# A change to a kernel

A Trainium2 kernel in raw Bass for eight cores. Each change is traced through the code before it is run; then its result is given, and at the end why.

## The inputs

From the reference program:

~~~python
D_MODEL = 1024
BATCH = 8
SEQ = 2048
DEPTH = 4
DEC_BATCH = 128
DEC_SEQ = 4
PAST_LEN = 16384
PAGE_SIZE = 128
N_MIXERS = 2
N_CONV = (DEPTH + 1) // 2
N_POOL = DEPTH // 2
CONV_W = 3
POOL_WINDOWS = (2, 4, 8, 16)
N_POOL_GROUPS = len(POOL_WINDOWS)
POOL_GROUP = D_MODEL // N_POOL_GROUPS
POOL_HIST = max(POOL_WINDOWS) - 1
D_FF = 2816
N_NORMS = 6
EPS = 1e-6
kernel_name = "macaron_conv_pool_hybrid_step"
def setup_inputs(seed: int = 0) -> dict:
    key = jax.random.key(seed)
    ks = jax.random.split(key, 14)
    f32 = jnp.float32
    nrm = lambda k, shape, sc: jax.random.normal(k, shape, f32) * sc
    return {
        "x_prompt": nrm(ks[0], (BATCH, SEQ, D_MODEL), 1.0),
        "x_sample": nrm(ks[1], (DEC_BATCH, DEC_SEQ, D_MODEL), 1.0),
        "state_conv": nrm(ks[2], (N_CONV, DEC_BATCH, CONV_W - 1, D_MODEL), 1.0),
        "state_pool": nrm(ks[3], (N_POOL, DEC_BATCH, POOL_HIST, D_MODEL), 1.0),
        "norm_gains": 1.0 + nrm(ks[4], (DEPTH, N_NORMS, D_MODEL), 0.1),
        "ffn_w_gate": nrm(ks[5], (DEPTH, 2, D_MODEL, D_FF), D_MODEL ** -0.5),
        "ffn_w_up": nrm(ks[6], (DEPTH, 2, D_MODEL, D_FF), D_MODEL ** -0.5),
        "ffn_w_down": nrm(ks[7], (DEPTH, 2, D_FF, D_MODEL), D_FF ** -0.5),
        "conv_w_in": nrm(ks[8], (N_CONV, D_MODEL, 3 * D_MODEL), D_MODEL ** -0.5),
        "conv_kernel": nrm(ks[9], (N_CONV, CONV_W, D_MODEL), CONV_W ** -0.5),
        "conv_w_out": nrm(ks[10], (N_CONV, D_MODEL, D_MODEL), D_MODEL ** -0.5),
        "pool_w_group": nrm(ks[11], (N_POOL, N_POOL_GROUPS, POOL_GROUP, POOL_GROUP), POOL_GROUP ** -0.5),
        "pool_scale": 1.0 + nrm(ks[12], (N_POOL, D_MODEL), 0.1),
    }
~~~

## The kernel

This version passes the check below. Parts that the changes do not touch are left out, as marked.

~~~python
import heapq
import numpy as np
import concourse.bass as bass
import concourse.mybir as mybir
from concourse.bass_utils import run_bass_kernel_spmd
F32 = mybir.dt.float32
BF16 = mybir.dt.bfloat16
AF = mybir.ActivationFunctionType
ALU = mybir.AluOpType
AX = mybir.AxisListType
D = 1024
NCH = 8
NFC = 22
G0 = 16
NPR = 1024
NSS = 8
NTOK = 1056
TS = 352
NTILE = 3
NPASS = 2
PAD = 16
ACW = PAD + TS
EPS = 1e-6
# ... lines 24 to 32 stand in the diff
def c_act(n, sb=False):
    return 0.172 + 0.000833 * n + (0.022 if sb else 0.0)
# ... lines 35 to 41 stand in the diff
class Sched:
    def __init__(self, nc):
        self.nc = nc
        self.ops = []
        self.lastw = {}
        self.readers = {}
        self.sem = {n: nc.alloc_semaphore("s_" + n) for n in ("pe", "act", "dve", "pool")}
# ... lines 49 to 62 left out
    def op(self, eng, fns, cost, reads=(), writes=(), vts=(), prio=0, margin=0.0, dma=None, nbytes=0,
           tbl=None, final=False, wvt=False):
        o = Op()
        o.idx = len(self.ops)
        o.eng = eng
        o.fns = fns if isinstance(fns, list) else [fns]
        o.cost = cost
        o.prio = (prio, o.idx)
        o.margin = margin
        o.tbl = tbl
        o.final = final
        o.dma = (self.dma_sem(dma), nbytes) if dma else None
        deps = {}
        def dep(d, kind):
            if d is not None and d is not o:
                if deps.get(d.idx, "war") == "war":
                    deps[d.idx] = kind
        for r in reads:
            dep(self.lastw.get(r), "raw")
        for w in writes:
            dep(self.lastw.get(w), "waw")
            for q in self.readers.get(w, ()):
                dep(q, "war")
        for r in reads:
            self.readers.setdefault(r, []).append(o)
        for w in writes:
            self.lastw[w] = o
            self.readers[w] = []
        o.valloc = []
        o.vuse = list(vts)
        for v in vts:
            if not self.vt_ops[v]:
# ... lines 95 to 101 stand in the diff
        o.ndep = len(deps)
        for d in deps:
            self.ops[d].succ.append(o)
        o.ready = 0.0
        o.end = None
        o.bank = None
        self.ops.append(o)
# ... lines 109 to 121 left out
    def deadlines(self):
# ... lines 123 to 128 left out
        for o in reversed(self.glob):
            d = due.get(o.idx, t + 50.0)
            end = d + o.cost
            for q in o.succ:
                end = min(end, late[q.idx] - (0.0 if q.eng == o.eng else LAT[o.eng]) - q.margin)
            for i in self.after.get(o.idx, ()):
                end = min(end, late[i] - LAT[o.eng])
# ... lines 136 to 151 left out
    def run(self):
# ... lines 153 to 157 left out
        self.after = {}
# ... lines 159 to 182 left out
        while done < n:
            best = None
            for e in engs:
# ... lines 186 to 191 left out
                while a:
                    pr, i = a[0]
                    o = ops[i]
                    if o.valloc:
# ... lines 196 to 199 left out
                        st = max(free[e], max(banks[b]["t"] for b in bk))
                    else:
                        st = free[e]
# ... lines 203 to 235 left out
            st, e, i, ina = best
# ... lines 237 to 351 left out
    def emit(self, streams, finals):
# ... lines 353 to 355 left out
        class FirstWait:
# ... lines 357 to 359 left out
            def __getattr__(self, name):
# ... lines 361 to 363 left out
                def g(*a, **k):
                    ins = attr(*a, **k)
                    if self._pend is not None and hasattr(ins, "_wait_ge"):
                        s_, v_ = self._pend
                        self._pend = None
                        ins._wait_ge(s_, v_)
# ... lines 370 to 380 left out
        with nc.Block() as block:
# ... lines 382 to 394 left out
            def _(h):
                replay("sp", h)
                for s, v in finals.items():
                    h.wait_ge(sem(s), v)
def build_program():
    nc = bass.Bass("TRN2", target_bir_lowering=False)
    S = Sched(nc)
    TW = NCH * TS
    x_in = nc.dram_tensor("x_in", [NPASS, NTILE, 128, TW], F32, kind="ExternalInput").ap()
    sconv = nc.dram_tensor("sconv", [2, NPASS, 128, NCH * 16], F32, kind="ExternalInput").ap()
    spool = nc.dram_tensor("spool", [2, NPASS, 128, NCH * NSS * 19], F32, kind="ExternalInput").ap()
# ... lines 406 to 410 left out
    params_d = nc.dram_tensor("params", [128, 256], F32, kind="ExternalInput").ap()
    y_o = nc.dram_tensor("y_o", [NPASS, NTILE, 128, TW], F32, kind="ExternalOutput").ap()
    cs_p = nc.dram_tensor("cs_p", [2, 128, NCH * 2], F32, kind="ExternalOutput").ap()
    cs_s = nc.dram_tensor("cs_s", [2, NPASS, 128, NCH * 16], F32, kind="ExternalOutput").ap()
    ps_p = nc.dram_tensor("ps_p", [2, 128, NCH * PAD], F32, kind="ExternalOutput").ap()
    ps_s = nc.dram_tensor("ps_s", [2, NPASS, 128, NCH * NSS * 19], F32, kind="ExternalOutput").ap()
    sb = nc.alloc_sbuf_tensor
    x = [sb(f"x{t}", [128, NCH, TS], F32) for t in range(NTILE)]
    h = [sb(f"h{t}", [128, NCH, TS], BF16) for t in range(NTILE)]
    accb = [sb(f"acc{t}", [128, NCH, ACW], F32) for t in range(NTILE + 1)]
# ... lines 421 to 427 stand in the diff
        return f, w, [("h", t, c) if own else ("sqp", c) for c in range(NCH)]
# ... lines 429 to 435 stand in the diff
    tiny = sb("tiny", [128, 1], F32)
    invc = sb("invc", [128, 4, PAD], F32)
    chist = sb("chist", [128, NCH, 16], F32)
    csamp = sb("csamp", [128, NCH, 16], F32)
    convh = sb("convh", [128, 2, NCH, 2], F32)
    poolh = sb("poolh", [128, 2, NCH, PAD], F32)
    pinit = sb("pinit", [128, 4], F32)
    tmpf = sb("tmpf", [128, 2, PAD], F32)
    wins = sb("wins", [128, 2, 64], F32)
    SCR = 2368
    scr = sb("scr", [128, SCR], F32)
# ... lines 447 to 449 left out
    SPW = NCH * NSS * 19
    winb = [scr[:, SPW + i * 368:SPW + (i + 1) * 368] for i in range(3)]
    CONV_KEYS = [("z", i, k) for i in range(3) for k in ("h", "m", "s", "sh")] + [("tb", i) for i in range(3)]
    POOL_KEYS = ["S0", "S1"] + [("win", i) for i in range(3)]
    banks = [nc.alloc_psum_tensor(f"ps{i}", [128, 512], F32) for i in range(NBANK)]
    def B(v):
        return banks[S.vbank[v]]
# ... lines 457 to 463 stand in the diff
             writes=[("x", 0, c) for c in (2 * i, 2 * i + 1)], dma=f"xs{i}", nbytes=2 * TS * 512, prio=-3)
    S.op("dve", lambda v: v.memset(ones_bf[:], 1.0), 0.2, writes=["ones"])
    S.op("dve", lambda v: v.memset(epst[:], EPS), 0.1, writes=["eps"])
    S.op("dve", lambda v: v.memset(convh[:], 0.0), 0.1, writes=[("convh", 0), ("convh", 1)])
    S.op("dve", lambda v: v.memset(poolh[:], 0.0), 0.3, writes=[("poolh", 0), ("poolh", 1)])
    for g in range(4):
        w = 2 << g
        S.op("pool", lambda v, g=g, w=w: v.memset(invc[:, g, :], 1.0 / w), 0.1, writes=[("invc", g)], prio=-3)
        for i in range(min(w - 1, 15)):
            S.op("pool", lambda v, g=g, i=i: v.memset(invc[:, g, i:i + 1], 1.0 / (i + 1)), 0.1, writes=[("invc", g)], prio=-3)
    gv = params[:, 0:192].rearrange("p (l n c) -> p l n c", l=NLAYER, n=6)
    for n in (1, 5):
# ... lines 476 to 484 stand in the diff
        st["ru"] = (u0 + n) % RG
        k = min(n, RG - u0)
        for i, u, k in ((0, u0, k), (k, 0, n - k)):
            if k:
                S.op("pool", lambda g_, i=i, u=u, k=k: g_.dma_start(out=ring[:, u:u + k, :].rearrange("p a b -> p (a b)"),
                                                                    in_=src[:, i * 256:(i + k) * 256]),
                     0.55, reads=st["behind"], writes=[("ru", u + a) for a in range(k)], dma=f"ring{st['ld'] % 28}", nbytes=k * 65536, prio=-1)
                st["ld"] += 1
# ... lines 493 to 496 left out
    def rk(units, b0, b1):
        return [("ru", u) for u in units[b0 // 2:(b1 + 1) // 2]]
    def role(a, new):
        ks = {"acc": [("acc", a, c) for c in range(NCH)] + [("ah", a)], "g0": [("g0", a, jj) for jj in range(G0)],
              "gc": [("gc", a, u, c) for u in range(2) for c in range(NCH)]}
        S.claim(ks[new], [k for r in ks if r != new for k in ks[r]])
    def piece(n, f, reads, v, vts):
        for b0 in range(0, n, PIECE):
            b1 = min(n, b0 + PIECE)
            def fo(pe, b0=b0, b1=b1):
                for b in range(b0, b1):
                    mm = f(pe, b, b == 0, b == n - 1)
# ... lines 509 to 520 stand in the diff
        def ones_mm(src, lo, hi, first, last, ks):
            def f(pe):
                for c in range(lo, hi):
                    mm = pe.matmul(B(v)[:, 0:TS], lhsT=ones_bf[:], rhs=src[:, c, :], start=(first and c == lo), stop=(last and c == hi - 1))
                return mm
            S.op("pe", f, (hi - lo) * MM, reads=["ones"] + ks, vts=[v], prio=P_STAT, margin=0.6)
        def add(dst, i0, i1, n, reads, writes):
            S.op("dve", lambda v_: v_.tensor_tensor(out=dst, in0=room[:, i0:i0 + n, :], in1=room[:, i1:i1 + n, :], op=ALU.add),
                 c_dve(n * TS), reads=reads, writes=writes, prio=P_CH, margin=0.1)
        if m == 8:
            for c0 in range(0, NCH, step):
                cs = list(range(c0, c0 + step))
# ... lines 533 to 539 stand in the diff
            add(room[:, 0:2, :], 0, 2, 2, fk(0, 4), fk(0, 2))
            srcs(range(4, 6), room[:, 2:4, :], [fk(2, 3), fk(3, 4)])
            add(room[:, 0:2, :], 0, 2, 2, fk(0, 4), fk(0, 2))
            srcs(range(6, 8), room[:, 2:4, :], [fk(2, 3), fk(3, 4)])
            if m == 2:
                add(sqs[q][:], 0, 2, 2, fk(0, 4), qk)
            else:
                add(room[:, 0:2, :], 0, 2, 2, fk(0, 4), fk(0, 2))
                add(sqs[q][:, 0:1, :], 0, 1, 1, fk(0, 2), qk)
            ones_mm(sqs[q], 0, m, True, True, qk)
        stat_finish(t, v)
    def sq_wide(t, src, key, off):
        def s(cs, out, oks):
            c0, n = cs[0], len(cs)
            S.op("act", lambda a: a.activation(out=out[:, 0:n, :], in_=src[:, c0:c0 + n, off:off + TS], func=AF.Square),
                 c_act(n * TS, True), reads=[(key, t, c) for c in cs], writes=sum(oks[0:n], []), prio=P_CH, margin=0.1)
        return s
    def bank_out(t, dc, v, gain, out, oks, sqscale=None, fin=False):
# ... lines 558 to 564 stand in the diff
        S.op("act", lambda a: a.activation(out=accb[a_][:, dc, PAD:ACW], in_=B(v)[:, 0:TS], func=AF.Copy, scale=params[:, gain:gain + 1]),
# ... lines 566 to 584 stand in the diff
        for hf in range(2):
            o = 4 * hf
            ak = [("acc", a_, o + i) for i in range(4)]
            xk = [("x", t, o + i) for i in range(4)]
            S.op("dve", lambda v, o=o: v.tensor_tensor(out=A[:, o:o + 4, PAD:ACW], in0=A[:, o:o + 4, PAD:ACW], in1=r4, op=ALU.mult),
                 c_dve(4 * TS), reads=ak + [("rr", b)], writes=ak, prio=P_CH, margin=0.1)
            S.op("dve", lambda v, o=o: v.tensor_tensor(out=x[t][:, o:o + 4, :], in0=x[t][:, o:o + 4, :],
# ... lines 592 to 598 stand in the diff
        for o, n in ((0, 3), (3, 3), (6, 2)):
            rn = bass.AP(rr[b][:].tensor, rr[b][:].offset, [list(rr[b][:].ap[0]), [0, n], [1, TS]])
            ak = [("acc", a_, o + i) for i in range(n)]
            xk = [("x", t, o + i) for i in range(n)]
            S.op("dve", lambda v, o=o, n=n, rn=rn: v.tensor_tensor(out=A[:, o:o + n, PAD:ACW], in0=A[:, o:o + n, PAD:ACW], in1=rn, op=ALU.mult),
                 c_dve(n * TS), reads=ak + [("rr", b)] + order, writes=ak, prio=P_CH)
            S.op("dve", lambda v, o=o, n=n: v.tensor_tensor(out=x[t][:, o:o + n, :], in0=x[t][:, o:o + n, :], in1=A[:, o:o + n, PAD:ACW], op=ALU.add),
                 c_dve(n * TS), reads=ak + xk, writes=xk, prio=P_CH)
            order = xk
            S.op("sp", lambda e, o=o, n=n: e.dma_start(out=y_o[p, t][:, o * TS:(o + n) * TS],
                                                       in_=x[t][:, o:o + n, :].rearrange("p a b -> p (a b)")), 0.06,
                 reads=xk, dma=f"yl{o}", nbytes=n * TS * 512, final=True)
    later = []
    def gview(t, u, jj):
        a_ = cur[t]
        if jj < G0:
            return accw[a_][:, jj * TS:(jj + 1) * TS], ("g0", a_, jj)
        return gt[u][:, jj - G0, :], ("g", u, jj - G0)
    def ffn_ab(t, u, jj, slot, k1=False):
        q = st["q"] % 3
        st["q"] += 1
        va, vb = S.vt(), S.vt()
        for v, o in ((va, 0), (vb, 8)):
            def fa(pe, v=v, o=o):
                for k in range(NCH):
                    mm = pe.matmul(B(v)[:, 0:TS], lhsT=blk(slot, o + k), rhs=h[t][:, k, :],
                                   start=(k == 0), stop=(k == NCH - 1))
                return mm
            if k1:
# ... lines 628 to 634 stand in the diff
             c_act(TS), writes=[("sa", q)], vts=[va], prio=P_EV, tbl="silu")
        gv_, gk = gview(t, u, jj)
        S.op("dve", lambda v_: v_.tensor_tensor(out=gv_, in0=B(vb)[:, 0:TS], in1=sa[q][:], op=ALU.mult),
             c_dve(TS), reads=[("sa", q)], writes=[gk], vts=[vb], prio=P_EV)
    def ffn_down(t, u, gains, wds, m, fin):
        gs = [gview(t, u, jj) for jj in range(NFC)]
        cur[t], cur[NTILE] = cur[NTILE], cur[t]
        role(cur[t], "acc")
        def half(cs, out, oks):
            for i, dc in enumerate(cs):
                v = S.vt()
                def f1(pe, b, s_, e_, v=v, dc=dc):
                    return pe.matmul(B(v)[:, 0:TS], lhsT=blk(wds[dc], b), rhs=gs[b][0], start=s_, stop=e_)
                piece(NFC, f1, lambda b0, b1, dc=dc: [g[1] for g in gs[b0:b1]] + rk(wds[dc], b0, b1), v, [v])
                bank_out(t, dc, v, gains + dc, out[:, i, :], oks[i], fin=fin)
        norm_stats(t, half, m, step=1 if fin else 4)
# ... lines 651 to 653 left out
    NWARM = 34
    def first_half():
        S.op("act", lambda a: a.activation(out=tiny[:], in_=epst[:], func=AF.Ln), 0.2, reads=["eps"], writes=["tiny"], prio=-3, tbl="lnexp")
        wv = S.vt()
        for i in range(NWARM):
            def wf(pe):
                for _ in range(4):
# ... lines 661 to 671 stand in the diff
                ffn_ab(0, 0, k, slots[k], k == 0)
            if k >= LEAD:
                ffn_ab(1, 0, k - LEAD, slots[k - LEAD], k == LEAD)
        for jj in range(G0):
            ffn_ab(2, 0, jj, slots[jj])
    def ffn(f, finish, m, first=False, extra=None):
        l, n = f // 2, 1 + 4 * (f % 2)
        if first:
            first_half()
            st["ord"] = 1
        else:
            slots = [load_ab(f, jj) for jj in range(G0)]
# ... lines 684 to 690 stand in the diff
        wds = [load_w(wd[f, dc], NFC // 2) for dc in range(NCH)]
        if extra is not None:
            extra()
        for t in range(NTILE):
            u = st["u"] % 2
            st["u"] += 1
            for jj in range(G0, NFC):
                ffn_ab(t, u, jj, slots[jj - G0])
            fin = f == 2 * NLAYER - 1 and m(t) == 8
            if fin:
                S.op("act", lambda a: a.activation(out=tiny[:], in_=epst[:], func=AF.Ln), 0.2, reads=["eps", ("sa", (st["q"] - 1) % 3)],
                     writes=["tiny"], prio=P_EV, tbl="lnexp")
            ffn_down(t, u, gcol(l, n, 0), wds, m(t), fin)
            while later:
                later.pop(0)()
            finish(t)
    def s6(ap):
        return ap.rearrange("p (s k) -> p s k", k=6)
    def s4(ap):
        return ap.rearrange("p (s k) -> p s k", k=4)
    def conv_tile(j, p, t, slots, wos, finish):
        last = p == NPASS - 1
        kcol = lambda k, c: 192 + (j * 3 + k) * 8 + c
        u = st["u"] % 2
        st["u"] += 1
        smp = t == NTILE - 1
        npr = NPR - 2 * TS if smp else TS
        W = npr + (48 if smp else 0)
        sp_ = cur[NTILE]
        def gc(c):
            return accw[sp_][:, (u * NCH + c) * TS:(u * NCH + c + 1) * TS]
        for c in range(NCH):
            iz = st["z"] % 3
            st["z"] += 1
            q = st["q"] % 3
            st["q"] += 1
# ... lines 727 to 744 left out
            if smp:
# ... lines 746 to 748 left out
                S.op("pool", lambda g_, z=z, c=c, npr=npr: g_.tensor_copy(
                    out=s6(z[:, 2 + npr:2 + npr + 48])[:, :, 0:2], in_=chist[:, c, :].rearrange("p (s k) -> p s k", k=2)),
                    0.2, reads=["chist"], writes=[("z", iz, "sh")], prio=P_EV)
                S.op("pool", lambda g_, z=z, c=c, npr=npr: g_.tensor_copy(
                    out=csamp[:, c, :].rearrange("p (s k) -> p s k", k=2), in_=s6(z[:, 2 + npr:2 + npr + 48])[:, :, 4:6]),
                    0.2, reads=zk, writes=[("csamp", c)], prio=P_EV)
            S.op("pool", lambda g_, z=z, c=c, npr=npr: g_.tensor_copy(out=convh[:, j, c, :], in_=z[:, npr:npr + 2]), 0.2,
                 reads=zk, writes=[("convh", j, c)], prio=P_EV)
            k0, k1, k2 = kcol(0, c), kcol(1, c), kcol(2, c)
            S.op("act", lambda a, z=z, t_=t_, W=W, k0=k0: a.activation(out=t_[:, 0:W], in_=z[:, 0:W], func=AF.Copy,
                                                                    scale=params[:, k0:k0 + 1]), c_act(W, True) + 0.09,
                 reads=zk + ["params"], writes=[("tb", iz)], prio=P_EV)
            for kk, off in ((k1, 1), (k2, 2)):
                S.op("dve", lambda v_, z=z, t_=t_, W=W, kk=kk, off=off: v_.scalar_tensor_tensor(
                    out=t_[:, 0:W], in0=z[:, off:off + W], scalar=params[:, kk:kk + 1], in1=t_[:, 0:W],
                    op0=ALU.mult, op1=ALU.add), c_dve(W), reads=zk + [("tb", iz)], writes=[("tb", iz)], prio=P_EV)
            S.op("dve", lambda v_, t_=t_, vb=vb, npr=npr, u=u, c=c: v_.tensor_tensor(
                out=gc(c)[:, 0:npr], in0=B(vb)[:, 0:npr], in1=t_[:, 0:npr], op=ALU.mult), c_dve(npr),
                reads=[("tb", iz)], writes=[("gc", sp_, u, c)], vts=[vb], prio=P_EV)
            if smp:
                S.op("dve", lambda v_, t_=t_, vb=vb, npr=npr, u=u, c=c: v_.tensor_tensor(
                    out=s4(gc(c)[:, npr:TS]), in0=s4(B(vb)[:, npr:TS]), in1=s6(t_[:, npr + 2:npr + 50])[:, :, 0:4], op=ALU.mult),
                    0.2, reads=[("tb", iz)], writes=[("gc", sp_, u, c)], vts=[vb], prio=P_EV)
        if smp:
            S.op("sp", lambda e: e.dma_start(out=cs_s[j, p], in_=csamp[:].rearrange("p a b -> p (a b)")), 0.06,
                 reads=[("csamp", c) for c in range(NCH)], dma="cs_s", nbytes=65536, final=True)
            if last:
                S.op("sp", lambda e: e.dma_start(out=cs_p[j], in_=convh[:, j].rearrange("p a b -> p (a b)")), 0.06,
                     reads=[("convh", j, c) for c in range(NCH)], dma="cs_p", nbytes=8192, final=True)
        def half(cs, out, oks):
            for i, dc in enumerate(cs):
                v = S.vt()
                def fw(pe, v=v, dc=dc):
                    for cc in range(NCH):
                        mm = pe.matmul(B(v)[:, 0:TS], lhsT=blk(wos[dc], cc), rhs=gc(cc),
                                       start=(cc == 0), stop=(cc == NCH - 1))
                    return mm
                gk = [("gc", sp_, u, cc) for cc in range(NCH)]
                S.op("pe", fw, NCH * MM, reads=gk + rk(wos[dc], 0, 8), vts=[v])
                bank_out(t, dc, v, gcol(2 * j, 3, dc), out[:, i, :], oks[i])
        norm_stats(t, half, M1)
        finish(t)
    def conv_mixer(l, p, finish):
# ... lines 792 to 798 stand in the diff
        role(cur[NTILE], "gc")
        for t in range(NTILE):
            conv_tile(j, p, t, slots, wos, finish)
    def pool_prep(l, p):
        j = l // 2
        S.claim(POOL_KEYS, CONV_KEYS)
        S.op("sp", lambda e: e.dma_start(out=scr[:, 0:SPW], in_=spool[j, p]), 0.06,
             writes=["S0", "S1"],
             dma="spool", nbytes=SPW * 512)
    def pool_tile(l, p, t, wpool, finish):
        j = l // 2
        last = p == NPASS - 1
        smp = t == NTILE - 1
        npr = NPR - 2 * TS if smp else TS
        a_ = cur[t]
        A = accb[a_]
        Sv = scr[:, 0:SPW].rearrange("p (a b) -> p a b", b=19)
        S.op("act", lambda a: a.activation(out=A[:, :, 0:PAD], in_=poolh[:, j], func=AF.Copy), 0.35,
             reads=[("poolh", j)], writes=[("ah", a_)], prio=P_CH)
        S.op("act", lambda a: a.activation(out=poolh[:, j], in_=A[:, :, npr:npr + PAD], func=AF.Copy), 0.35,
             reads=[("acc", a_, c) for c in range(NCH)], writes=[("poolh", j)], prio=P_CH)
        if smp:
            S.op("act", lambda a: a.activation(
                out=scr[:, 0:SPW].rearrange("p (c s k) -> p c s k", c=NCH, k=19)[:, :, :, 15:19],
                in_=A[:, :, PAD + npr:ACW].rearrange("p c (s k) -> p c s k", k=4), func=AF.Copy),
                 0.5, reads=[("acc", a_, c) for c in range(NCH)] + ["S0"], writes=["S1"], prio=P_CH)
            S.op("sp", lambda e: e.dma_start(out=ps_s[j, p], in_=scr[:, 0:SPW]), 0.06, reads=["S0", "S1"], dma="ps_s",
                 nbytes=SPW * 512, final=True)
            if last:
                S.op("sp", lambda e: e.dma_start(out=ps_p[j], in_=poolh[:, j].rearrange("p a b -> p (a b)")), 0.06,
                     reads=[("poolh", j)], dma="ps_p", nbytes=65536, final=True)
        for g in range(4):
            w = 2 << g
            if g >= 2:
                S.op("dve", lambda v_, g=g, w=w: v_.tensor_reduce(out=pinit[:, 2 * g - 4:2 * g - 2], in_=A[:, 2 * g:2 * g + 2, PAD - w:PAD],
# ... lines 834 to 847 stand in the diff
                    w2 = winb[k2_]
                    S.op("pool", lambda v_, w2=w2, c=c: v_.tensor_tensor(out=w2[:, 0:npr + 2], in0=A[:, c, PAD - 2:PAD + npr],
                                                                         in1=A[:, c, PAD - 3:PAD - 1 + npr], op=ALU.add),
                         c_pool(npr), reads=uk, writes=[("win", k2_)], prio=P_CH)
                    S.op("pool", lambda v_, w2=w2, win=win: v_.tensor_tensor(out=win[:, 0:npr], in0=w2[:, 2:2 + npr],
                                                                             in1=w2[:, 0:npr], op=ALU.add),
                         c_pool(npr), reads=[("win", k2_)], writes=[("win", k)], prio=P_CH)
                else:
# ... lines 856 to 862 stand in the diff
                    out=h[t][:, c, o0:npr], in0=win[:, o0:npr], scalar=1.0 / w, in1=A[:, c, PAD + o0:PAD + npr],
                    op0=ALU.mult, op1=ALU.subtract), c_dve(npr), reads=uk + [("win", k)], writes=[("h", t, c)],
                    prio=P_CH, margin=0.1)
                if first:
                    S.op("dve", lambda v_, win=win, g=g, c=c: v_.tensor_tensor(out=tmpf[:, c % 2, :], in0=win[:, 0:PAD], in1=invc[:, g, :], op=ALU.mult),
                         0.2, reads=[("win", k), ("invc", g)], writes=[("tmpf", c % 2)], prio=P_CH)
                    S.op("dve", lambda v_, c=c: v_.tensor_tensor(out=h[t][:, c, 0:PAD], in0=tmpf[:, c % 2, :], in1=A[:, c, PAD:2 * PAD], op=ALU.subtract),
                         0.2, reads=[("tmpf", c % 2)] + uk, writes=[("h", t, c)], prio=P_CH)
            if smp:
                a0 = scr[:, g * 2 * NSS * 19:(g + 1) * 2 * NSS * 19]
                S.op("dve", lambda v_, g=g, w=w, a0=a0: v_.tensor_reduce(
                    out=wins[:, g % 2, :].rearrange("p (a b) -> p a b", b=4), in_=win_view(a0, w), axis=AX.X, op=ALU.add),
# ... lines 875 to 880 stand in the diff
                        reads=[("wins", g % 2), "S0", "S1"], writes=[("h", t, c)], prio=P_CH)
        def half(cs, out, oks):
            for i, dc in enumerate(cs):
                v = S.vt()
                g = dc // 2
                def fp(pe, v=v, dc=dc, g=g):
                    for cc in range(2):
                        o_ = (g * 2 + cc) * 2 + dc % 2
                        mm = pe.matmul(B(v)[:, 0:TS], lhsT=blk(wpool, o_), rhs=h[t][:, 2 * g + cc, :], start=(cc == 0), stop=(cc == 1))
# ... lines 890 to 897 stand in the diff
        return bass.AP(base.tensor, base.offset, [list(base.ap[0]), [19, 2 * NSS], [1, 4], [1, w]])
    def load_x(p, t, eng, parts, behind=(), prio=-2):
        n = NCH // parts
        for i in range(parts):
            S.op(eng, lambda e, i=i: e.dma_start(out=x[t][:, n * i:n * i + n, :].rearrange("p a b -> p (a b)"),
                                                 in_=x_in[p, t][:, n * i * TS:(i + 1) * n * TS]), 0.55 if eng == "pool" else 0.06, reads=behind,
                 writes=[("x", t, c) for c in range(n * i, n * i + n)], dma=f"x{eng}{t}{i}", nbytes=n * TS * 512, prio=(prio if behind else -1) if eng == "pool" else 0)
    def store_y(p, t):
        for hf in range(2):
            S.op("sp", lambda e, hf=hf: e.dma_start(out=y_o[p, t][:, hf * 4 * TS:(hf + 1) * 4 * TS],
                                                    in_=x[t][:, 4 * hf:4 * hf + 4, :].rearrange("p a b -> p (a b)")), 0.06,
                 reads=[("x", t, c) for c in range(4 * hf, 4 * hf + 4)], dma=f"y{t}{hf}", nbytes=4 * TS * 512, final=True)
    for p in range(NPASS):
        for l in range(NLAYER):
            conv = l % 2 == 0
            if not conv:
                pool_prep(l, p)
# ... lines 915 to 926 stand in the diff
                    return
                postnorm(t)
                if l + 1 < NLAYER:
                    prenorm(l + 1, 0, t, M1)
                else:
                    store_y(p, t)
# ... lines 933 to 939 stand in the diff
                conv_mixer(l, p, fin2)
            last = p == NPASS - 1 and l == NLAYER - 1
            ffn(2 * l + 1, fin3, lambda t, last=last: 8 if last and t == NTILE - 1 else M1)
    S.plan(PLAN)
    S.finish()
    nc._sched = S
# ... lines 946 to 966 left out
def make_inputs(x_prompt, x_sample, state_conv, state_pool, norm_gains, ffn_w_gate, ffn_w_up, ffn_w_down,
# ... lines 968 to 971 left out
    shared["params"] = build_params(f(norm_gains), f(conv_kernel), f(pool_scale))
    in_maps = []
    for i in range(N_CORES):
        xin = np.empty((NPASS, NTILE, 128, NCH, TS), np.float32)
        sc = np.empty((2, NPASS, 128, NCH, NSS, 2), np.float32)
        sp = np.zeros((2, NPASS, 128, NCH, NSS, 19), np.float32)
        for p in range(NPASS):
            b0 = i * 16 + p * NSS
            tok = np.concatenate([x_prompt[i, p * NPR:(p + 1) * NPR], x_sample[b0:b0 + NSS].reshape(NSS * 4, D)], 0)
# ... lines 981 to 1014 left out
~~~

## The check

Each version is built for the chip and then run in the instruction-level simulator with its race detector on. The run must end, and the outputs must be finite and agree with the reference within bounds. A version can fail by a data race, a semaphore race, a deadlock, NaN or inf, wrong values, a read of memory that it has not written, or a refusal by the build. The simulator fills memory that was never written with NaN and refuses most reads of bytes that still belong to an earlier tile.

## Change 1, to the kernel above

~~~diff
--- before.py
+++ after.py
@@ -24,9 +24,12 @@
 N_CORES = 8
 PLAN = 4
 PIECE = 11
-M1, MP1, MP2, MP3, MP4 = 1, 8, 8, 8, 1
+M1 = 1
+MP = ((1, 1, 1), (8, 8, 8), (1, 1, 1), (1, 1, 8))
+WIDE = ((0, 1, 0), (0, 1, 0))
+COPY = (0, 0, 0)
 NLAYER = 4
-RG = 150
+RG = 149
 NBANK = 8
 LAT = {"pe": 0.22, "act": 0.10, "dve": 0.10, "pool": 0.12, "sp": 0.05}
 MM = 0.1490
@@ -35,7 +38,7 @@
 def c_dve(n):
     return 0.150 + 0.001042 * n
 def c_pool(n):
-    return 0.190 + 0.00217 * n
+    return 0.200 + 0.0023 * n
 class Op:
     __slots__ = ("eng", "fns", "cost", "prio", "deps", "succ", "ndep", "ready", "end", "dma", "valloc",
                  "vuse", "bank", "margin", "tbl", "tok", "final", "idx", "clock", "deps0", "key")
@@ -95,7 +98,8 @@
                 o.valloc.append(v)
             else:
                 for q in self.vt_ops[v]:
-                    dep(q, "raw" if q.eng == "pe" or wvt else "war")
+                    if wvt or q.eng == "pe":
+                        dep(q, "raw")
             self.vt_ops[v].append(o)
         o.deps = deps
         o.succ = []
@@ -421,7 +425,7 @@
     accw = [a[:].rearrange("p a b -> p (a b)").bitcast(BF16) for a in accb]
     cur = list(range(NTILE)) + [NTILE]
     sqp = sb("sqp", [128, 4, TS], F32)
-    sqs = [sb(f"sqs{i}", [128, 2, TS], BF16) for i in range(2)]
+    sqs = [sb(f"sqs{i}", [128, 1, TS], BF16) for i in range(3)]
     def sq_room(t, own):
         f = h[t][:].rearrange("p a b -> p (a b)").bitcast(F32).rearrange("p (a b) -> p a b", b=TS) if own else sqp[:]
         w = h[t][:] if own else sqp[:].rearrange("p a b -> p (a b)").bitcast(BF16).rearrange("p (a b) -> p a b", b=TS)
@@ -429,7 +433,7 @@
     gt = [sb(f"gt{i}", [128, NFC - G0, TS], BF16) for i in range(2)]
     ring = sb("ring", [128, RG, 256], BF16)
     sa = [sb(f"sa{i}", [128, TS], F32) for i in range(3)]
-    rr = [sb(f"rr{i}", [128, TS], F32) for i in range(2)]
+    rr = [sb(f"rr{i}", [128, TS], F32) for i in range(NTILE)]
     params = sb("params_sb", [128, 272], F32)
     ones_bf = sb("ones_bf", [128, 128], BF16)
     epst = sb("epst", [128, 1], F32)
@@ -457,7 +461,7 @@
     def gcol(l, n, c):
         return (l * 6 + n) * 8 + c
     P_STAT, P_EV, P_CH = -2, 0, 1
-    S.op("sp", lambda e: e.dma_start(out=params[:, 0:256], in_=params_d), 0.43, writes=["params0"], dma="params", nbytes=131072)
+    S.op("sp", lambda e: e.dma_start(out=params[:, 0:256], in_=params_d), 0.43, writes=["params0"], dma="params", nbytes=131072, prio=-4)
     for i in range(4):
         S.op("sp", lambda e, i=i: e.dma_start(out=x[0][:, 2 * i:2 * i + 2, :].rearrange("p a b -> p (a b)"),
                                               in_=x_in[0, 0][:, 2 * i * TS:(2 * i + 2) * TS]), 0.43,
@@ -476,9 +480,11 @@
         S.op("dve", lambda v, n=n: v.tensor_scalar(out=gv[:, :, n, :], in0=gv[:, :, n, :], scalar1=0.5, scalar2=None, op0=ALU.mult),
              0.2, reads=["params0"], writes=["params"])
     for j in range(2):
+        S.op("dve", lambda v, j=j: v.tensor_scalar(out=params[:, 240 + j * 8:242 + j * 8], in0=params[:, 240 + j * 8:242 + j * 8], scalar1=0.5,
+                                                   scalar2=None, op0=ALU.mult), 0.1, reads=["params0"], writes=["params"])
         S.op("dve", lambda v, j=j: v.tensor_tensor(out=params[:, 256 + j * 8:264 + j * 8], in0=params[:, 240 + j * 8:248 + j * 8],
-                                                   in1=gv[:, 2 * j + 1, 3, :], op=ALU.mult), 0.2, reads=["params0"], writes=["params"])
-    st = {"ru": 0, "ld": 0, "q": 0, "u": 0, "z": 0, "w": 0, "sqs": 0, "behind": [("x", 0, 2)], "ord": 1}
+                                                   in1=gv[:, 2 * j + 1, 3, :], op=ALU.mult), 0.2, reads=["params", "params0"], writes=["params"])
+    st = {"ru": 0, "ld": 0, "q": 0, "u": 0, "z": 0, "w": 0, "sqs": 0, "behind": [("invc", g) for g in range(4)], "ord": 1}
     def load_w(src, n):
         u0 = st["ru"]
         units = [(u0 + i) % RG for i in range(n)]
@@ -509,12 +515,12 @@
                 return mm
             S.op("pe", fo, (b1 - b0) * MM, reads=reads(b0, b1), vts=[v])
     def stat_finish(t, v):
-        b = t % 2
+        b = t
         S.op("act", [lambda a: a.activation(out=B(v)[:, 0:TS], in_=B(v)[:, 0:TS], func=AF.Ln, scale=1.0 / D, bias=epst[:, 0:1]),
                      lambda a: a.activation(out=rr[b][:], in_=B(v)[:, 0:TS], func=AF.Exp, scale=-0.5)],
              2 * c_act(TS) + 0.15, reads=["eps"], writes=[("rr", b)], vts=[v], prio=P_CH, margin=0.2, tbl="lnexp", wvt=True)
     def norm_stats(t, srcs, m, own=True, step=4):
-        b = t % 2
+        b = t
         v = S.vt(stat=True)
         room, room8, keys = sq_room(t, own)
         fk = lambda lo, hi: keys[2 * lo:2 * hi]
@@ -533,7 +539,7 @@
                 srcs(cs, room8[:, c0:c0 + step, :], [[keys[c]] for c in cs])
                 ones_mm(room8, c0, c0 + step, c0 == 0, c0 + step == NCH, [keys[c] for c in cs])
         else:
-            q = st["sqs"] % 2
+            q = st["sqs"] % 3
             st["sqs"] += 1
             qk = [("sqs", q)]
             srcs(range(4), room, [fk(i, i + 1) for i in range(4)])
@@ -558,7 +564,8 @@
         sc = dict(scale=params[:, sqscale:sqscale + 1]) if sqscale is not None else {}
         a_ = cur[t]
         if fin:
-            S.op("act", lambda a: a.activation(out=out, in_=B(v)[:, 0:TS], func=AF.Square), c_act(TS), writes=oks, vts=[v], prio=P_EV)
+            S.op("act", lambda a: a.activation(out=out, in_=B(v)[:, 0:TS], func=AF.Square, **sc), c_act(TS) + (0.09 if sc else 0.0),
+                 reads=["params"] if sc else [], writes=oks, vts=[v], prio=P_EV)
             S.op("dve", lambda d: d.tensor_scalar(out=accb[a_][:, dc, PAD:ACW], in0=B(v)[:, 0:TS], scalar1=params[:, gain:gain + 1], scalar2=None,
                                                   op0=ALU.mult), c_dve(TS), reads=["params"], writes=[("acc", a_, dc)], vts=[v], prio=P_EV)
             return
@@ -566,19 +573,31 @@
              c_act(TS) + 0.09, reads=["params"], writes=[("acc", a_, dc)], vts=[v], prio=P_EV)
         S.op("act", lambda a: a.activation(out=out, in_=B(v)[:, 0:TS], func=AF.Square, **sc),
              c_act(TS) + (0.09 if sc else 0.0), reads=["params"], writes=oks, vts=[v], prio=P_EV)
-    def prenorm(l, n, t, m, to_u=False, step=4):
-        b = t % 2
+    def prenorm(l, n, t, m, to_u=False, step=4, wide=False):
+        b = t
         norm_stats(t, sq_wide(t, x[t], "x", 0), m, step=step)
         a_ = cur[t]
+        if wide:
+            for c in range(NCH):
+                g = gcol(l, n, c)
+                S.op("act", lambda a, c=c, g=g: a.activation(out=accb[a_][:, c, PAD:ACW], in_=x[t][:, c, :], func=AF.Copy, scale=params[:, g:g + 1]),
+                     c_act(TS, True) + 0.07, reads=["params", ("x", t, c)], writes=[("acc", a_, c)], prio=P_CH, margin=0.1)
+            r4 = bass.AP(rr[b][:].tensor, rr[b][:].offset, [list(rr[b][:].ap[0]), [0, 4], [1, TS]])
+            for o in (0, 4):
+                dst = accb[a_][:, o:o + 4, PAD:ACW] if to_u else h[t][:, o:o + 4, :]
+                S.op("dve", lambda v, o=o, dst=dst: v.tensor_tensor(out=dst, in0=accb[a_][:, o:o + 4, PAD:ACW], in1=r4, op=ALU.mult),
+                     c_dve(4 * TS), reads=[("acc", a_, c) for c in range(o, o + 4)] + [("rr", b)],
+                     writes=[("acc", a_, c) if to_u else ("h", t, c) for c in range(o, o + 4)], prio=P_CH, margin=0.1)
+            return
         for c in range(NCH):
             g = gcol(l, n, c)
             dst = accb[a_][:, c, PAD:ACW] if to_u else h[t][:, c, :]
             S.op("dve", lambda v, c=c, g=g, dst=dst: v.scalar_tensor_tensor(
                 out=dst, in0=x[t][:, c, :], scalar=params[:, g:g + 1], in1=rr[b][:], op0=ALU.mult, op1=ALU.mult),
-                c_dve(TS) + 0.02, reads=[("x", t, c), ("rr", b), "params"], writes=[("acc", a_, c) if to_u else ("h", t, c)],
+                c_dve(TS) + (0.18 if to_u else 0.06), reads=[("x", t, c), ("rr", b), "params"], writes=[("acc", a_, c) if to_u else ("h", t, c)],
                 prio=P_CH, margin=0.1)
     def postnorm(t):
-        b = t % 2
+        b = t
         a_ = cur[t]
         A = accb[a_]
         r4 = bass.AP(rr[b][:].tensor, rr[b][:].offset, [list(rr[b][:].ap[0]), [0, 4], [1, TS]])
@@ -592,7 +611,7 @@
                                                        in1=A[:, o:o + 4, PAD:ACW], op=ALU.add),
                  c_dve(4 * TS), reads=ak + xk, writes=xk, prio=P_CH, margin=0.1)
     def last_out(p, t):
-        b = t % 2
+        b = t
         a_ = cur[t]
         A = accb[a_]
         order = []
@@ -628,7 +647,7 @@
                 for k in range(NCH):
                     S.op("pe", lambda pe, v=v, o=o, k=k: pe.matmul(B(v)[:, 0:TS], lhsT=blk(slot, o + k), rhs=h[t][:, k, :],
                                                                    start=(k == 0), stop=(k == NCH - 1)),
-                         MM, reads=[("h", t, k)] + rk(slot, o + k, o + k + 1), vts=[v])
+                         MM, reads=[("h", t, k)] + rk(slot, o + k, o + k + 1), writes=["main_order"] if st["ord"] else [], vts=[v])
                 continue
             S.op("pe", fa, NCH * MM, reads=[("h", t, k) for k in range(NCH)] + rk(slot, o, o + 8), writes=["main_order"] if st["ord"] else [], vts=[v])
         S.op("act", lambda a: a.activation(out=sa[q][:], in_=B(va)[:, 0:TS], func=AF.Silu),
@@ -661,11 +680,11 @@
                     mm = pe.matmul(B(wv)[:, 0:128], lhsT=ones_bf[:], rhs=ones_bf[:], start=True, stop=True)
                 return mm
             S.op("pe", wf, 0.36, reads=["ones"], vts=[wv], prio=20)
-        load_x(0, 1, "pool", 4, [("x", 0, 2)])
+        load_x(0, 1, "pool", 2, st["behind"])
         slots = [load_w(wab[0, 0][:, 0:1024], 4) + load_w(wab[0, 0][:, 1024:2048], 4)] + [load_ab(0, jj) for jj in range(1, G0)]
-        load_x(0, 2, "pool", 2, [("x", 0, 2)], -1)
+        load_x(0, 2, "pool", 2, st["behind"], -1)
         prenorm(0, 0, 0, 8, step=2)
-        prenorm(0, 0, 1, 8, step=2)
+        prenorm(0, 0, 1, 8, step=4)
         prenorm(0, 0, 2, M1)
         for k in range(G0 + LEAD):
             if k < G0:
@@ -684,7 +703,7 @@
             for t in range(NTILE):
                 role(cur[t], "g0")
                 for jj in range(G0):
-                    ffn_ab(t, 0, jj, slots[jj])
+                    ffn_ab(t, 0, jj, slots[jj], jj == 0 and f % 2 == 1)
                 while later:
                     later.pop(0)()
         slots = [load_ab(f, jj) for jj in range(G0, NFC)]
@@ -792,7 +811,7 @@
         j = l // 2
         last = p == NPASS - 1
         S.claim(CONV_KEYS, POOL_KEYS)
-        S.op("sp", lambda e: e.dma_start(out=chist[:].rearrange("p a b -> p (a b)"), in_=sconv[j, p]), 0.06,
+        S.op("sp", lambda e: e.dma_start(out=chist[:].rearrange("p a b -> p (a b)"), in_=sconv[j, p]), 0.06, reads=[("x", 1, 7)] if p == j == 0 else [],
              writes=["chist"], dma="chist", nbytes=65536)
         slots = [load_w(wci[j, c], 12) for c in range(NCH)]
         wos = [load_w(wco[j, dc], 4) for dc in range(NCH)]
@@ -834,14 +853,20 @@
                                                                  axis=AX.X, op=ALU.add), 0.2,
                      reads=[("ah", a_)], writes=[("pinit", g)], prio=P_CH)
             for c in (2 * g, 2 * g + 1):
-                k = st["w"] % 3
-                st["w"] += 1
-                win = winb[k]
+                if g:
+                    k = st["w"] % 3
+                    st["w"] += 1
+                    win = winb[k]
                 uk = [("acc", a_, c), ("ah", a_)]
                 if g == 0:
-                    S.op("pool", lambda v_, win=win, c=c: v_.tensor_tensor(out=win[:, 0:npr], in0=A[:, c, PAD:PAD + npr],
-                                                                           in1=A[:, c, PAD - 1:PAD - 1 + npr], op=ALU.add),
-                         c_pool(npr), reads=uk, writes=[("win", k)], prio=P_CH)
+                    S.op("pool", lambda v_, c=c: v_.tensor_tensor(out=h[t][:, c, 0:npr], in0=A[:, c, PAD - 1:PAD - 1 + npr],
+                                                                  in1=A[:, c, PAD:PAD + npr], op=ALU.subtract),
+                         c_pool(npr), reads=uk, writes=[("h", t, c)], prio=P_CH)
+                    if p == 0 and t == 0:
+                        S.op("pool", lambda v_, c=c: v_.tensor_tensor(out=h[t][:, c, 0:1], in0=A[:, c, PAD:PAD + 1],
+                                                                      in1=A[:, c, PAD:PAD + 1], op=ALU.subtract),
+                             0.2, reads=uk, writes=[("h", t, c)], prio=P_CH)
+                    continue
                 elif g == 1:
                     k2_ = st["w"] % 3
                     st["w"] += 1
@@ -856,7 +881,7 @@
                     S.op("dve", lambda v_, win=win, c=c, w=w: v_.tensor_tensor_scan(
                         out=win[:, 0:npr], data0=A[:, c, PAD:PAD + npr], data1=A[:, c, PAD - w:PAD - w + npr],
                         initial=pinit[:, c - 4:c - 3], op0=ALU.add, op1=ALU.subtract),
-                        0.15 + 0.0021 * npr, reads=uk + [("pinit", g)], writes=[("win", k)], prio=P_CH)
+                        0.15 + 0.0024 * npr, reads=uk + [("pinit", g)], writes=[("win", k)], prio=P_CH)
                 first = p == 0 and t == 0
                 o0 = PAD if first else 0
                 S.op("dve", lambda v_, win=win, c=c, w=w, o0=o0: v_.scalar_tensor_tensor(
@@ -875,6 +900,12 @@
                     0.15 + 0.00105 * 64 * w, reads=["S0", "S1"], writes=[("wins", g % 2)], prio=P_CH)
                 for cc in range(2):
                     c = 2 * g + cc
+                    if g == 0:
+                        S.op("dve", lambda v_, w=w, c=c, cc=cc: v_.scalar_tensor_tensor(
+                            out=s4(h[t][:, c, npr:TS]), in0=Sv[:, c * NSS:(c + 1) * NSS, 15:19], scalar=-2.0,
+                            in1=s4(wins[:, 0, cc * 32:cc * 32 + 32]), op0=ALU.mult, op1=ALU.add), 0.2,
+                            reads=[("wins", 0), "S0", "S1"], writes=[("h", t, c)], prio=P_CH)
+                        continue
                     S.op("dve", lambda v_, g=g, w=w, c=c, cc=cc: v_.scalar_tensor_tensor(
                         out=s4(h[t][:, c, npr:TS]), in0=s4(wins[:, g % 2, cc * 32:cc * 32 + 32]), scalar=1.0 / w,
                         in1=Sv[:, c * NSS:(c + 1) * NSS, 15:19], op0=ALU.mult, op1=ALU.subtract), 0.2,
@@ -890,8 +921,8 @@
                     return mm
                 hk = [("h", t, 2 * g), ("h", t, 2 * g + 1)]
                 S.op("pe", fp, 2 * MM, reads=hk + rk(wpool, g * 4, g * 4 + 4), writes=["pool_order"], vts=[v], prio=P_STAT, margin=0.6)
-                bank_out(t, dc, v, 256 + j * 8 + dc, out[:, i, :], oks[i], 240 + j * 8 + dc)
-        norm_stats(t, half, MP3, own=False)
+                bank_out(t, dc, v, 256 + j * 8 + dc, out[:, i, :], oks[i], 240 + j * 8 + dc, fin=COPY[t])
+        norm_stats(t, half, MP[2][t], own=False)
         finish(t)
     def win_view(a0, w):
         base = a0[:, 15 - w + 1:15 - w + 2]
@@ -915,12 +946,12 @@
             wpool = []
             def fin1(t, l=l, p=p, conv=conv, wpool=wpool):
                 postnorm(t)
-                prenorm(l, 2, t, M1 if conv else MP2, to_u=not conv)
+                prenorm(l, 2, t, M1 if conv else MP[1][t], to_u=not conv, wide=not conv and WIDE[0][t])
                 if not conv:
                     pool_tile(l, p, t, wpool, fin2)
             def fin2(t, l=l, conv=conv):
                 postnorm(t)
-                prenorm(l, 4, t, M1 if conv else MP4)
+                prenorm(l, 4, t, M1 if conv else MP[3][t], wide=not conv and WIDE[1][t])
             def fin3(t, l=l, p=p):
                 if p == NPASS - 1 and l == NLAYER - 1 and t == NTILE - 1:
                     last_out(p, t)
@@ -933,7 +964,7 @@
                     if p + 1 < NPASS:
                         load_x(p + 1, t, "sp", 2)
                         later.append(lambda t=t: prenorm(0, 0, t, M1))
-            ffn(2 * l, fin1, lambda t, conv=conv: M1 if conv else MP1, p == 0 and l == 0,
+            ffn(2 * l, fin1, lambda t, conv=conv: M1 if conv else MP[0][t], p == 0 and l == 0,
                 None if conv else lambda l=l, wpool=wpool: wpool.extend(load_w(wpl[l // 2], 8)))
             st["behind"] = []
             if conv:
~~~

### Trace

1. Hunks in order.
- Constants: `MP`, `WIDE`, `COPY` per tile; `RG` 150 to 149.
- `c_pool` and other cost edits: scheduling only.
- `op`: among earlier users of a virtual PSUM tile, the dependency is kept only when `wvt` or the earlier op is on pe.
- `sqs`: three [128,1,TS] buffers, index `% 3`.
- `rr`: three buffers, `b = t` everywhere.
- params DMA priority; columns 240+8j, 241+8j halved; the product op also reads "params".
- `st["behind"]` becomes the `invc` keys.
- `bank_out` with `fin`: Square gains `**sc`.
- `prenorm`: new `wide` branch through `accb[a_]`.
- `ffn_ab` k1 matmuls write "main_order"; k1 is used for jj 0 of odd f.
- `load_x(0, 1)` in 2 parts; prenorm step 4; `chist` DMA reads ("x",1,7).
- Pool group 0 rewritten, prompt and sample parts.
- `norm_stats` m values taken from `MP`.

2. The dropped `vts` dependency. Before, `dep(q, "raw" if q.eng == "pe" or wvt else "war")` tied every user of a bank to all earlier users. After, an earlier act or dve user gives no edge unless `wvt`. The question: which banks have two non-pe users on different engines?
- `ffn_ab`: `va` has Silu on act only; `vb` has the multiply on dve only.
- conv: `vb` has two printed dve readers, one engine. Lines 727 to 744 are left out.
- `stat_finish`: `wvt=True`, all edges kept, one act op.
- `bank_out` without `fin`: Copy and Square, both on act, both only reading the bank.
- `bank_out` with `fin`: Square on act and `tensor_scalar` on dve, both reading `B(v)[:, 0:TS]`.
- pe after pe (pieces, warm-up) keeps "raw".

3. Is the `fin` branch reached? `COPY = (0, 0, 0)` keeps it out of the pool mixer. In `ffn`, `fin = f == 2 * NLAYER - 1 and m(t) == 8`: f = 7, and m(t) is `8 if last and t == NTILE - 1`, so p = 1, t = 2. There `norm_stats(t, half, m, step=1 if fin else 4)` calls `half` for dc = 0 to 7, each calling `bank_out(..., fin=fin)` with `sqscale=None`.

4. Keys of the two ops for dc = 0. Square: `reads=[]` (sc empty), `writes=oks`, here [("h",2,0)], `vts=[v]`. dve: `reads=["params"]`, `writes=[("acc", a_, 0)]`, `vts=[v]`. No key is shared. Both get "raw" on the two pe pieces (blocks 0 to 10, 11 to 21). The dve op formerly had "war" on the Square; now q.eng is "act" and wvt is False, so no edge forms.

5. Does anything else order them? Square of dc depends on pe, on the last writer of ("h",2,dc), an earlier dve op of `prenorm`, and on earlier readers of that key, which are pe. The dve op depends on pe, params and the claim on the acc keys; the claim covers pe readers of g0. Neither depends on the other. dc = 4: the down matmuls for dc 4 do not depend on either reader of that same bank. dc = 7: `last_out` follows both and orders nothing between them. So for all eight banks both engines are released by the same pe completion and read one bank, all four quadrants. The Trainium skill, page PSUM — Partial Sum Buffer, states that a ScalarE read with a VectorE read on one bank and quadrant raises the collision error and returns wrong data, reads against reads included. The bank handling in `run` (lines 237 to 351) is left out. The printed lines leave the pair unordered: a bank conflict.

6. `sqs` shape. With m = 1 the only write is `sqs[q][:, 0:1, :]` and `ones_mm(sqs[q], 0, 1, ...)` reads row 0. The branch `m == 2` would use two rows, but `MP` and `M1` hold only 1 and 8. Key ("sqs", q) follows q = 0, 1, 2, 0. In range.

7. Space per partition. sqs: 2×2×352×2 = 2816 becomes 3×352×2 = 2112, −704. rr: +1408. ring: −512. Net +192 bytes; the total cannot be formed because lines are left out.

8. Ring of 149. The largest printed run of loads before use is conv: 8×12 + 8×4 = 128 units, below 149. In `ffn`, `load_ab` is left out; the first slot has 8 units, giving 16×8 = 128, then 6×8 + 8×11 + 8 = 144 with `wpool`. Those 144 are declared after the G0 readers and are distinct mod 149. `wpool` lands at units 136 to 143 of that run and no load is declared before `pool_tile` reads it. The wrap split `k = min(n, RG - u0)` follows RG.

9. `rr[t]`: writer `stat_finish` and readers `prenorm`, `postnorm`, `last_out` all use b = t and key ("rr", t); t ≤ 2 fits three buffers.

10. Group 0 arithmetic. The reference term is (A[i] + A[i−1])/2 − A[i] = (A[i−1] − A[i])/2. The new h is A[i−1] − A[i], twice that. Output chunks dc 0 and 1 take group 0 only (`g = dc // 2`). Column 240+8j+dc is halved for dc 0, 1, which corrects the Square scale, and the product into 256+8j follows it through `reads=["params", ...]`. First token: window of one gives 0, written by A − A. Samples: −2·S + (S[i−1] + S[i]) = S[i−1] − S[i], same factor. The `continue` skips only the rest of the c loop; the `if smp` block still runs, and writes to ("h", t, c) chain by "waw". The pool op touches SBUF only.

11. Halving and "params0". The halving reads "params0" and writes "params", so it waits on the DMA and chains behind the gain ops. Later users read "params", whose last writer is the j = 1 product.

12. m = 1 with `own=False`. `sq_room` returns the fp32 `sqp` [128,4,TS] with keys ("sqp", c). `srcs(range(4), room, ...)` fills rows 0 to 3 before the first `add`; rows 2, 3 are refilled after it under `fk(2,3)`, `fk(3,4)`. Written before read.

13. `wide`, tile 1. In `fin1`, `postnorm` reads and writes ("acc", a_, c); the act Copy then writes those keys and waits on them. The dve multiply reads them and ("rr", 1), in place when `to_u`, else into ("h", 1, c), after the squares' readers. Result x·g·rr matches the narrow path. The buffer's later role "g0" passes through `role`.

14. Start-up. `invc` memsets are declared before the loads that read their keys. `load_x(0, 1, "pool", 2, ...)` writes chunks 0 to 3 and 4 to 7 under names xpool10, xpool11; step 4 reads exactly those sets. `chist` waits on a writer of ("x",1,7), declared earlier, so no cycle. k1 accumulation keeps `start=(k == 0)` on one bank, with pe edges kept.

15. Weighing. Values, shapes and indices close in steps 6 to 14; the space margin stays unsummed. The one open fault is step 5: act and dve read the same PSUM bank with no edge, for eight banks at the last FFN of tile 2, pass 1. The forecast is a bank conflict reported as a data race, near the end of the run.

Verdict before the run: it fails with a data race (chance of passing: 36 in 100).

### Result

The version failed with a data race.

~~~text
PsumBankConflict: PSUM bank conflict (core 0): Activation READ(ps5) and the earlier DVE READ(ps5) both use PSUM bank 5, partitions 0-31, and nothing orders them: the earlier instruction is DVE instruction #3043 and engine Activation is only synchronized with DVE instructions through #3042.
Prior Instruction I-37726 : DVE TensorScalarPtr wait:S[s_pe]>=3907 out=[dt.float32@acc2_set+16:[[2944, 128], [1, 352]]] in=[dt.float32@ps5_set:[[512, 128], [1, 352]], dt.float32@params_sb_set+184:[[272, 128], [1, 1]]] op0=AluOpType.mult reverse0=False op1=AluOpType.bypass reverse1=False apply_transpose=False is_tensor_scalar_addr=False is_scalar_tensor_tensor=False is_tensor_tensor_scan=False negate_second_output=False  update:S[s_dve]++1
Current Instruction I-33477 : ACT Activation wait:S[s_pe]>=3907 out=[dt.bfloat16@h2_set:[[2816, 128], [1, 352]]] in=[dt.float32@ps5_set:[[512, 128], [1, 352]], 0, 1, 0] func=ActivationFunctionType.Square  update:S[s_act]++1
~~~

## Trying a fix

Step 5 found this pair: ps5 is read by the DVE `tensor_scalar` (params column 184, so dc 0 of the last FFN; #3043) and by the Square into h2. Both wait only for s_pe 3907. `op` must restore the edge between users of one bank on different engines.

~~~diff
--- before.py
+++ after.py
@@ -99,5 +99,5 @@
             else:
                 for q in self.vt_ops[v]:
-                    if wvt or q.eng == "pe":
+                    if wvt or q.eng == "pe" or q.eng != eng:
                         dep(q, "raw")
             self.vt_ops[v].append(o)
~~~

Each fin `tensor_scalar` now depends on its Square, so the eight bank pairs are ordered, and any mixed pair in left-out lines is covered as well. Same-engine edges stay dropped, as the change intended. New edges point from earlier to later declared operations, as before the change, so they add no cycle and no space. The remaining risk is a value fault or a scheduling effect that the first message hid; steps 6 to 14 show none. Chance of passing: 87 in 100.

The patched version passed the check.

The pass confirms that the kept edge orders the pair, and that the first message hid no fault that the patch leaves in place. Whether the left-out lines held another mixed pair, which the patch would order too, the pass does not show. The patched version was not run on a chip. The patch cures the fault and gives up only the freedom between users of one PSUM tile on different engines: they may neither overlap nor run in the other order. The cause's "`op` must restore the edge" is too strong: `wvt=True` on the fin `tensor_scalar` would also tie it to its Square. The try's "Same-engine edges stay dropped" holds only for two act or two dve users without `wvt`; pe after pe always kept its edge.

## Why change 1 failed

The rule is in the message: two engines may not use one bank and quadrant with nothing to order them, even when both only read; the Trainium skill, page PSUM — Partial Sum Buffer, has it for uses at once. Before the change, the `"war"` edge in `op` put the dve op behind the Square. By that page a chip raises a collision error when the reads overlap, and the readers mostly get wrong data.

The trace in hindsight. Steps 4 and 5 decided it, and both hold. The sums recount: net +192 bytes, 128 and 144 ring units.

Step 5 left the bank handling in `run` open; the message shows it did not order the pair. The build accepted the space that step 7 could not total. Step 5 rested on the unprinted `claim`, step 8 on the unprinted `load_ab`, step 10 on an unprinted reference formula.

The message shows dc = 0 alone; the "eight banks" of steps 5 and 15 are eight virtual tiles whose physical banks the printed lines do not give. The failing run gave no verdict on the values. The patched version, which keeps every other line of the change, passed, so its outputs agree with the reference within the bounds. The trace named no second fault, and none showed.

To carry over. When a scheduler drops edges between users of a PSUM tile, list every bank and quadrant that two different engines use, for reading or writing, rarely taken branches included, and check that some chain of remaining dependencies still orders the two accesses.
